# A change to a kernel

A Trainium2 kernel in raw Bass. Each change is traced through the code before it is run; then its result is given, and at the end why.

## The inputs

From the reference program:

~~~python
D_MODEL = 1024
BATCH = 1
SEQ = 256
DEPTH = 2
GRID_W = 64
CTX_LEN = 256
EPS = 1e-6
NEG_INF = -1e30
NA_HEADS = 8
NA_HEAD_DIM = 64
NA_WIDTH = NA_HEADS * NA_HEAD_DIM
NA_KH = 8
NA_KW = 16
SGU_GROUPS = 8
SGU_WIDTH = D_MODEL - NA_WIDTH
SGU_GROUP_DIM = SGU_WIDTH // SGU_GROUPS
SGU_CHUNK = 128
HYB_IN = 3 * NA_WIDTH + 2 * SGU_WIDTH
RET_HEADS = 8
RET_QK_DIM = D_MODEL // RET_HEADS
RET_V_DIM = 2 * RET_QK_DIM
RET_QK_WIDTH = RET_HEADS * RET_QK_DIM
RET_V_WIDTH = RET_HEADS * RET_V_DIM
RET_CHUNK = 128
RET_IN = 2 * RET_QK_WIDTH + 2 * RET_V_WIDTH
ROPE_BASE = 10000.0
D_FF = 2816
CONV_W = 3
N_EVEN = (DEPTH + 1) // 2
N_ODD = DEPTH // 2
N_META = 16
A_HEADS = 4
A_WIDTH = D_MODEL
A_HEAD_DIM = A_WIDTH // A_HEADS
A_CHUNK = 64
B_WIDTH = D_MODEL
B_BLOCKS = 8
B_BLOCK_DIM = B_WIDTH // B_BLOCKS
B_CONV = 4
LRU_C = 8.0
C_HEADS = D_MODEL // 128
C_QK_DIM = D_MODEL // (2 * C_HEADS)
C_V_DIM = 2 * C_QK_DIM
ROT_DIM = C_QK_DIM // 4
ROPE_THETA = 500000.0
Q_BLOCK = 128
def setup_inputs(seed=0):
    out = dict(first_inputs(seed))
    for name, value in second_inputs(seed + 1).items():
        if name != "x":
            out[name + "_2"] = value
    return out
def setup_inputs(seed=0):
    import zlib
    import numpy as np
    out = dict(_drawn_inputs(seed))
    spreads = {}
    factors = {'na_rpb': 21.572,
     'ffn_conv_b': 3.295,
     'lru_conv_b_2': 3.748,
     'lru_b_r_2': 64.0,
     'lru_b_i_2': 63.764,
     'c_lambda_2': 8.0,
     'c_subln_2': 3.688}
    for name, (base, spread) in spreads.items():
        noise = np.random.default_rng([zlib.crc32(name.encode()), seed]).standard_normal(out[name].shape)
        drawn = base * np.exp(spread * noise) if base else spread * noise
        out[name] = __import__('jax').numpy.asarray(drawn.astype(out[name].dtype))
    for name, factor in factors.items():
        out[name] = (out[name] * factor).astype(out[name].dtype)
    return out
~~~

## The kernel

This version passes the check below. Parts that the changes do not touch are left out, as marked.

~~~python
from contextlib import ExitStack
import math
import numpy as np
import concourse.bass as bass
from concourse import mybir
F32 = mybir.dt.float32
F32R = mybir.dt.float32r
ALU = mybir.AluOpType
ACT = mybir.ActivationFunctionType
AX = mybir.AxisListType
P = 128
D = 1024
DC = D // P
SEQ = 256
CTX = 256
META = 16
T1 = CTX + SEQ
# ... lines 18 to 29 left out
    at, n = {}, 0
# ... lines 31 to 36 left out
        at[name] = n
# ... lines 38 to 74 left out
    half, before = {"act": 0, "dve": 0}, None
    for p in projections:
        p.slot0, p.tile0, p.freed0 = slot, tile, freed[p.freed_by]
        owner += [(p.freed_by, p.freed0 + s + 1) for s in range(p.n)]
        p.bank_of = [owner[slot + s - 2] if slot + s >= 2 else None for s in range(min(2, p.n))]
        p.solo_of, p.halves = [], []
        before = before if p.solo else None
        for s in range(p.n if p.solo else 0):
            p.solo_of.append(before or owner[(slot + s - 1) // 2 * 2])
            half[p.freed_by] += 1
            p.halves.append(half[p.freed_by])
            before = (p.freed_by, half[p.freed_by], freed[p.freed_by] + s + 1)
        slot, tile = slot + p.n, tile + p.n * p.tiles
        freed[p.freed_by] += p.n
        p.last = False
        p.next = None
        p.peel = p.freed0 < 2 or p.name in ("ffn0_in0", "mlp0_in0")
    for p, q in zip(projections, projections[1:]):
        p.next = q
    return {p.name: p for p in projections}
class Step:
    def __init__(self, p, i, b):
        self.p, self.i, self.b = p, i, b
        self.s = b if i is None else 2 * i + b
    def parity(self, ahead=0):
        return (self.p.slot0 + self.b + ahead) % 2
    def turn(self, ahead=0):
        n = (self.p.slot0 + self.b + ahead) // 2
        return n if self.i is None else self.i + n
    def tile(self, c):
        return self.p.tile0 + self.s * self.p.tiles + c + 1
def each_slot(eng, p, body, peel=False, after=None):
    if after:
        for s in range(p.n):
            body(Step(p, None, s))
            after(s)
        return
    first = min(2, p.n) if p.peel or peel else 0
    pairs = (p.n - 1 - first) // 2
    if pairs < 2:
        pairs = 0
    for s in range(first):
        body(Step(p, None, s))
    if pairs:
        with eng.Fori(0, pairs) as i:
            for b in range(2):
                body(Step(p, i, first + b))
    for s in range(first + 2 * pairs, p.n):
        body(Step(p, None, s))
def stack_kernel(nc, t, out, layers):
    proj = _number(layers)
    ctx = ExitStack()
    with ctx:
        base = 16512
        def at(name, shape, offset, dt=F32):
            assert offset + 4 * int(np.prod(shape[1:])) <= 229344 - base, name
            return nc.alloc_sbuf_tensor_at(name, shape, dt, offset=base + offset)
        KB = 1024
        w_raw = at("w_raw", [P, 2, SLOT], 0)
        w_hi = at("w_hi", [P, 2, SLOT], 16 * KB, F32R)
        w_lo = at("w_lo", [P, 2, SLOT], 32 * KB, F32R)
        X = at("X", [P, DC, T1], 48 * KB)
        HB = 4352 * 4
        h0 = 64 * KB
        c0 = h0 + 2 * HB
        at_const = [c0]
        def const(name, shape):
            t = at(name, shape, at_const[0])
            at_const[0] += (4 * int(np.prod(shape[1:])) + 31) // 32 * 32
            return t
        vec = const("vec", [P, NVEC])
        ident = const("ident", [P, P])
        ones = const("ones", [P, P])
        swap_ret = const("swap_ret", [P, P])
        swap_c = const("swap_c", [P, P])
        head_sel = const("head_sel", [P, 4, P])
        one_row = const("one_row", [P, T2])
        rope_ret = const("rope_ret", [P, 2, SEQ])
        cvec = at("cvec", [P, DC, 62], at_const[0])
        rope_c = const("rope_c", [P, 2, T2])
        dist = const("dist", [P, SEQ])
# ... lines 156 to 165 stand in the diff
        sq_acc = at("sq_acc", [P, T1], nt0 + 12 * KB)
        sq = at("sq", [P, 2, T1], nt0 + 2 * KB)
        root = at("root", [P, T1], nt0 + 6 * KB)
        rstd = at("rstd", [P, T1], nt0 + 8 * KB)
        nt = at("nt", [P, 2, T1], nt0 + 10 * KB)
        n32 = at("n32", [P, 2, T1], nt0 + 14 * KB)
        ada_first = [at(f"ada_first{i}", [P, SLOT], o) for i, o in enumerate(
            (nt0 + 18 * KB, A + 50 * KB, A, A + 8 * KB, A + 16 * KB, A + 24 * KB, A + 34 * KB, A + 42 * KB))]
        ada_ring = at("ada_ring", [P, 2, SLOT], nt0 + 18 * KB)
        ada_rows = [at("ada_rows0", [P, 2, 256], A + 32 * KB), at("ada_rows1", [P, 1, 256], h0 + 16 * KB)]
        sq2 = at("sq2", [P, 2, T2], A + 85 * KB)
        sq2_acc = at("sq2_acc", [P, T2], A + 88 * KB)
        root2 = at("root2", [P, T2], A + 90 * KB)
        rstd2 = at("rstd2", [P, T2], A + 92 * KB)
        sq4 = at("sq4", [P, 2, T2], A + 53 * KB)
        root4 = at("root4", [P, T2], A + 58 * KB)
        last = at("last", [P, DC, SEQ], h0)
        F_hi = {T1: at("Fhi512", [P, FFH, T1], A + 16 * KB, F32R), SEQ: at("Fhi256", [P, FFH, SEQ], A + 16 * KB, F32R),
                T2: at("Fhi272", [P, MLH, T2], A + 16 * KB, F32R)}
        F_lo = {T1: at("Flo512", [P, FFH, T1], A + 38 * KB, F32R), SEQ: at("Flo256", [P, FFH, SEQ], A + 38 * KB, F32R),
                T2: at("Flo272", [P, MLH, T2], A + 38 * KB, F32R)}
        cgu = at("cgu", [P, 2, 2, T1], A + 60 * KB)
        sg = at("sg", [P, 2, T1], A + 68 * KB)
        hid = at("hid", [P, 2, T1], A + 72 * KB)
        hid2 = at("hid2", [P, 2, 2, T2], A + 72 * KB)
        g_sb = at("g_sb", [P, 4, T1], A + 16 * KB)
        u_sb = at("u_sb", [P, 4, T1], A + 52 * KB)
        v_sb = at("v_sb", [P, 4, 512], A)
        k_sb = at("k_sb", [P, 4, T1], A + 24 * KB)
        q_sb = at("q_sb", [P, 4, T1], A + 32 * KB)
        rpb = at("rpb", [P, 8, 6, GRID_W], A + 40 * KB)
        sgu_w = at("sgu_w", [P, 8, P], A + 52 * KB)
        sgu_b = at("sgu_b", [P, 4, P], A + 56 * KB)
        gT = at("gT", [P, 4, 512], A + 62 * KB)
        sgu_x = at("sgu_x", [P, 512], A + 70 * KB)
        s_sb = at("s_sb", [P, 2, 2, T1], A + 8 * KB)
        pT = at("pT", [P, 2, 2, 4, SEQ], A + 60 * KB)
        SG_hi, SG_lo = at("SGhi", [P, 4, T1], A + 16 * KB, F32R), at("SGlo", [P, 4, T1], A + 52 * KB, F32R)
        AT_hi, AT_lo = at("AThi", [P, 4, T1], A + 32 * KB, F32R), at("ATlo", [P, 4, T1], A + 24 * KB, F32R)
        rk = at("rk", [P, 8, T1], A)
        ro = at("ro", [P, 8, 2, SEQ], A)
        rv = at("rv", [P, 4, 2048], A + 16 * KB)
        rv_out = at("rv_out", [P, 4, 2048], A + 16 * KB, F32R)
        r_ctx = at("r_ctx", [P, 2, SEQ], A + 88 * KB)
        rq = at("rq", [P, 8, SEQ], A + 48 * KB)
        rg = at("rg", [P, 16, SEQ], A + 56 * KB)
        r_dist = at("r_dist", [P, 2, 2, SEQ], A + 72 * KB)
        r_dec = [at(f"r_dec{i}", [P, 4, SEQ], A + (76 + 4 * i) * KB) for i in range(2)]
        r_rope = at("r_rope", [P, 2, 2, SEQ], A + 80 * KB)
        r_e = at("r_e", [P, 2, SEQ], A + 84 * KB)
        r_rs = at("r_rs", [P, 2, SEQ], A + 86 * KB)
        r_sq = at("r_sq", [P, 2, SEQ], A + 90 * KB)
        qk = at("qk", [P, 16, T2], A)
        AB_hi, AB_lo = at("ABhi", [P, 8, T2], A, F32R), at("ABlo", [P, 8, T2], A + 8 * 4 * T2, F32R)
        vF = at("vF", [P, 8, T2], A + 17 * KB)
        og = at("og", [P, 8, T2], A + 26 * KB)
        xb = at("xb", [P, 8, T2], A + 35 * KB)
        gate = at("gate", [P, 8, T2], A + 44 * KB)
        vT = at("vT", [P, 3, D], A + 53 * KB)
        l_t1 = at("l_t1", [P, 2, T2], A + 78 * KB - 256)
        IF = at("IF", [P, 12, T2], A + 65 * KB)
        c_mask = at("c_mask", [P, 2, T2], A + 80 * KB)
        lru_w = at("lru_w", [P, 2, 8, P], A + 84 * KB)
        m0, m1 = h0 + 8 * 4 * T2, h0 + HB + 8 * 4 * T2
        m_Dk = at("m_Dk", [P, 3, T2], m0)
        m_P = at("m_P", [P, 3, T2], m0 + 12 * T2)
        m_E = at("m_E", [P, T2], m0 + 24 * T2)
        m_ad = at("m_ad", [P, T2], m0 + 28 * T2)
        m_h = at("m_h", [P, 2, T2], m1)
        m_sqr = at("m_sqr", [P, 2, T2], m1 + 8 * T2)
        m_rt = at("m_rt", [P, 2, T2], m1 + 16 * T2)
        l_e2 = at("l_e2", [P, 2, T2], m1 + 24 * T2)
        cq = at("cq", [P, 8, T2], A)
        ck = at("ck", [P, 8, T2], A + 9 * KB)
        cvF = at("cvF", [P, 8, T2], A + 18 * KB)
        cvT = at("cvT", [P, 3, D], A + 27 * KB)
        c_sb = at("c_sb", [P, 3, 2, T2], A + 39 * KB)
        cP = at("cP", [P, 2, 3, SEQ], A + 46 * KB)
        c_rope = at("c_rope", [P, 2, 2, T2], A + 53 * KB)
        co = at("co", [P, 4, SEQ], A + 58 * KB)
        csq = at("csq", [P, 2, SEQ], A + 62 * KB)
        crt = at("crt", [P, 4, SEQ], A + 64 * KB)
        c_table = at("c_table", [P, 2, T2], A + 69 * KB)
        wk = ctx.enter_context(nc.psum_tensor("wk", [P, 4, 512], F32))
        acc = ctx.enter_context(nc.psum_tensor("acc", [P, 4, 512], F32))
        sems = {}
        def sem(name):
            sems[name] = ctx.enter_context(nc.semaphore(name))
            return sems[name]
        w_loaded = [sem("w_loaded0"), sem("w_loaded1")]
        hi_done, lo_done = sem("w_hi_done"), sem("w_lo_done")
        acc_ready = sem("acc_ready")
        freed = {"act": sem("acc_freed_act"), "dve": sem("acc_freed_dve")}
# ... lines 259 to 438 left out
        def act_ada_pair(act, i):
# ... lines 440 to 442 left out
            act.activation(ada_rows[0][:, i % 2, :], wk[:, 1 + i % 2, 0:256], ACT.Copy).then_inc(ada_staged, 1)
        def act_ada(act, first, last):
            for s in range(first, last):
                n, a, b, _ = ada_group(s - ADA_FIRST)
                act.wait_ge(ada_used, s + 1)
                if s - ADA_FIRST == b - 1:
                    if n >= 1:
                        act.wait_ge(ada_done, ADA_PAIRS + n)
                    act.activation(ada_rows[1][:, 0, :], wk[:, 2, 0:256], ACT.Copy).then_inc(ada_staged, 1)
# ... lines 452 to 454 left out
        def pe_ada_first(pe):
            pe.wait_ge(s_cvec, 1)
            for i in range(ADA_PAIRS):
# ... lines 458 to 465 left out
                for c in range(2):
                    o = wk[:, 3, 0:32].rearrange("p (j x) -> p j x", j=2)[:, :, 4 * i + 2 * c:4 * i + 2 * c + 2]
                    mm = pe.matmul(o, ada_rows[0][:, i % 2, c * P:(c + 1) * P],
# ... lines 469 to 478 left out
        def pe_ada_close(pe, g):
# ... lines 480 to 483 left out
            for c in range(2):
                o = wk[:, 3, x:x + 4 * w].rearrange("p (j x) -> p j x", x=4)[:, :, 2 * c:2 * c + 2]
                mm = pe.matmul(o, ada_rows[1][:, 0, c * P:(c + 1) * P], V("pad", 0, 2 * w).rearrange("p (j s) -> p j s", s=2),
# ... lines 487 to 502 left out
        def dve_plain(dve, name, after=None):
# ... lines 504 to 586 left out
        def act_norm(act, j, meanwhile=None, between=None):
# ... lines 588 to 602 left out
            for c in range(DC):
# ... lines 604 to 611 left out
                act.activation(H_hi[n][:, c, 0:n], n32[:, c % 2, 0:n], ACT.Copy).then_inc(hhi_ready, 1)
        def dve_norm(dve, j, meanwhile=None):
# ... lines 614 to 619 left out
            def lo(c):
                dve.wait_ge(hhi_ready, DC * j + c + 1)
                dve.tensor_tensor(H_lo[n][:, c, 0:n], n32[:, c % 2, 0:n], H_hi[n][:, c, 0:n].bitcast(F32),
# ... lines 623 to 631 left out
        def act_scaled(act, j, c):
# ... lines 633 to 643 left out
            act.activation(H_hi[T2][:, c, 0:n], x, ACT.Identity, scale=NORMS[j][3](0, c)).then_inc(hhi_ready, 1)
        def dve_scaled(dve, j, c):
            n = WIDTH[j]
            dve.wait_ge(hhi_ready, DC * j + c + 1)
            dve.scalar_tensor_tensor(H_lo[T2][:, c, 0:n], X[:, c, T1 - n:T1], NORMS[j][3](0, c),
                                     H_hi[T2][:, c, 0:n].bitcast(F32), ALU.mult, ALU.subtract).then_inc(h_ready, 1)
# ... lines 650 to 694 left out
        def act_first_norm(act):
            def hi(i):
# ... lines 697 to 704 left out
                for c in (2 * i, 2 * i + 1):
                    act.wait_ge(n32_ctx, c + 1)
                    act.wait_ge(n32_ready, c + 1)
                    act.activation(H_hi[T1][:, c, :], n32[:, c % 2, :], ACT.Copy).then_inc(hhi_ready, 1)
# ... lines 709 to 725 left out
        def dve_first_norm(dve):
# ... lines 727 to 741 left out
            for i in range(4):
# ... lines 743 to 755 left out
                for c in (2 * i, 2 * i + 1):
                    dve.wait_ge(hhi_ready, c + 1)
                    dve.tensor_tensor(H_lo[T1][:, c, :], n32[:, c % 2, :], H_hi[T1][:, c, :].bitcast(F32),
# ... lines 759 to 849 left out
        def act_ffn_in(act, layer, half, after=None):
# ... lines 851 to 965 left out
        def pe_ffn(pe, layer, half, j, after_in=None, after_out=None):
            n = proj[ffn_name(layer, half, "in")].T
            f0 = (2 * layer + half) * FFH
            project(pe, ffn_name(layer, half, "in"), lambda k: H_hi[n][:, k, :], lambda k: H_lo[n][:, k, :],
# ... lines 970 to 1003 left out
        def dve_copy_tokens(dve, name, dst, after=None):
# ... lines 1005 to 1578 left out
        def dve_add(dve, name, after=None, meanwhile={}, scaled=None):
# ... lines 1580 to 1615 left out
        def pe_mlp(pe, layer, j):
            for half in range(2):
                g0 = (2 * layer + half) * MLH
                n = (T2, SEQ)[layer]
                project(pe, f"mlp{layer}_in{half}", lambda k: H_hi[T2][:, k, 0:n], lambda k: H_lo[T2][:, k, 0:n],
# ... lines 1621 to 1945 left out
        def act_lru(act):
# ... lines 1947 to 1952 left out
            for i in range(4):
                act.wait_ge(l_h, 3 * i + 3)
                act.activation(H_hi[T2][:, 8 + 2 * i:10 + 2 * i, :], XC[:, 2 * i:2 * i + 2, :], ACT.Copy).then_inc(l_hi, 1)
# ... lines 1956 to 1982 left out
        def dve_lru(dve, link):
# ... lines 1984 to 1993 left out
            def low(i):
                dve.wait_ge(l_hi, i + 1)
                dve.tensor_tensor(H_lo[T2][:, 8 + 2 * i:10 + 2 * i, :], XC[:, 2 * i:2 * i + 2, :],
                                  H_hi[T2][:, 8 + 2 * i:10 + 2 * i, :].bitcast(F32), ALU.subtract).then_inc(l_lo, 1)
# ... lines 1998 to 2112 left out
        def pe_c_stage(pe, x_hi, x_lo):
            for s in range(C_OUT):
                project(pe, C_SLOTS[s], x_hi, x_lo, need=h_need(pe, 6) if s == 0 else None, fill=lambda _, j, s=s: pe_c(pe, s, j, 16))
            project(pe, "c_outa", lambda k: H_hi[T2][:, 8 + k, 0:SEQ], lambda k: H_lo[T2][:, 8 + k, 0:SEQ],
# ... lines 2117 to 2119 left out
            project(pe, "c_outb", lambda k: H_hi[T2][:, 12 + k, 0:SEQ], lambda k: H_lo[T2][:, 12 + k, 0:SEQ],
# ... lines 2121 to 2164 left out
        def act_c_hi(act, h):
            act.wait_ge(c_fin, 2 * h + 2)
            act.activation(H_hi[T2][:, 8 + h, 0:SEQ], co[:, h % 4, :], ACT.Copy).then_inc(c_hi, 1)
# ... lines 2168 to 2280 left out
        def dve_c_lo(dve, h):
            dve.wait_ge(c_hi, h + 1)
            dve.tensor_tensor(H_lo[T2][:, 8 + h, 0:SEQ], co[:, h % 4, :], H_hi[T2][:, 8 + h, 0:SEQ].bitcast(F32),
# ... lines 2284 to 2529 left out
        def _(pe):
            pe_first_norm(pe)
            pe_ada_first(pe)
            hyb = (lambda k: H_hi[T1][:, k, :], lambda k: H_lo[T1][:, k, :])
# ... lines 2534 to 2558 left out
            ret = (lambda k: H_hi[T1][:, k, LAT:T1], lambda k: H_lo[T1][:, k, LAT:T1])
# ... lines 2560 to 2572 left out
            second = (lambda k: H_hi[T2][:, k, :], lambda k: H_lo[T2][:, k, :])
# ... lines 2574 to 2583 left out
            project(pe, "ab_out1", lambda k: H_hi[T2][:, 8 + k, :], lambda k: H_lo[T2][:, 8 + k, :],
# ... lines 2585 to 2692 left out
    at = np.arange(8)[None, None, :, None, None] * 465 + rows * 31 + cols
# ... lines 2694 to 2706 left out
~~~

## The check

Each version is built for the chip and then run in the instruction-level simulator with its race detector on. The run must end, and the outputs must be finite and agree with the reference within bounds. A version can fail by a data race, a semaphore race, a deadlock, NaN or inf, wrong values, a read of memory that it has not written, or a refusal by the build. The simulator fills memory that was never written with NaN and refuses most reads of bytes that still belong to an earlier tile.

## Change 1, to the kernel above

~~~diff
--- before.py
+++ after.py
@@ -156,10 +156,10 @@
         mod = const("mod", [P, 2, 48, 2])
         gains = const("gains", [P, 2, 4, 2, DC])
         tiny = const("tiny", [P, 96])
-        A = at_const[0]
-        H_hi = {T1: at("Hhi512", [P, DC, T1], h0, F32R), SEQ: at("Hhi256", [P, 16, SEQ], h0, F32R),
+        A = (at_const[0] + 127) // 128 * 128 + 64
+        H_hi = {T1: at("Hhi512", [P, DC, T1], h0 + 64, F32R), SEQ: at("Hhi256", [P, 16, SEQ], h0 + 64, F32R),
                 T2: at("Hhi272", [P, 16, T2], h0, F32R)}
-        H_lo = {T1: at("Hlo512", [P, DC, T1], h0 + HB, F32R), SEQ: at("Hlo256", [P, 16, SEQ], h0 + HB, F32R),
+        H_lo = {T1: at("Hlo512", [P, DC, T1], h0 + HB + 64, F32R), SEQ: at("Hlo256", [P, 16, SEQ], h0 + HB + 64, F32R),
                 T2: at("Hlo272", [P, 16, T2], h0 + HB, F32R)}
         Y = at("Y", [P, DC, T1], A)
         nt0 = A + 60 * KB - 256
~~~

### Trace

1. Hunk list.
 - `A` changes from `at_const[0]` to that value rounded up to 128, plus 64. Every buffer written as `A + ...`, and `nt0` with it, moves by one common amount.
 - `Hhi512` and `Hhi256` start 64 bytes later, at `h0 + 64`; `Hhi272` stays at `h0`.
 - `Hlo512` and `Hlo256` start at `h0 + HB + 64`; `Hlo272` stays.
 - No semaphore, PSUM bank, shape or loop is altered.

2. Does the move of `A` change overlaps among A-based buffers? All share the shift, so their mutual distances are unchanged. Below them are the constants, which end at `at_const[0]`, and the new `A` is at least 64 bytes above that. The bottom is safe. The new offset stays a multiple of 4, as a 4-byte dtype needs.

3. Does the top still fit? The limit is 229344 - 16512 = 212832. The `w_raw` region gives SLOT = 16384/(2*4) = 2048 if it fills its 16 KB. Then `ada_ring` ends at A + 60*1024 - 256 + 18*1024 + 16384 = A + 96000, and A may be at most 116832. The constants start at c0 = 65536 + 34816 = 100352. Without `vec` they add 512*4 + 2048 + 1088 + 2048 + 2176 + 1024 + 768 + 512 + 384 = 12096. So the old A is 112448 plus the size of `vec`. NVEC is in a left-out part, so the total cannot be formed. Growth lies between 64 and 160 bytes, since constants are rounded to 32. A refusal is possible but not shown.

4. Do the shifted H tensors stay in their own halves? HB = 17408. `Hhi512` holds 8*512*4 = 16384 bytes and now covers h0+64 to h0+16448. `Hhi256` holds 16*256*4 = 16384, the same range. Both end before h0+17408, where the low half starts. `Hlo512` ends at h0+HB+16448, below c0 = h0+2*HB. No constant is touched, and X ends at 64 KB = h0.

5. What else lives in the 1024 bytes between 16384 and 17408 of the high half? One line is `at("ada_rows1", [P, 1, 256], h0 + 16 * KB)`. It covers h0+16384 to h0+17408. Before the change `Hhi512` ended exactly at h0+16384, so the two were disjoint. Now h0+16384 to h0+16448 belongs to both. In elements, flat H index 4080 to 4095 is `H_hi[T1][:, 7, 496:512]`, and it shares bytes with `ada_rows[1][:, 0, 0:16]`. The low half has no such neighbour in the printed placements.

6. Are both live together? The first norm fills H with `act.activation(H_hi[T1][:, c, :], n32[:, c % 2, :], ACT.Copy)`; c = 0 covers h0+64 to h0+2112, c = 3 covers h0+6208 to h0+8256, and c = 7 covers h0+14400 to h0+16448. PE order is `pe_first_norm`, `pe_ada_first`, then the projections with `hyb = (lambda k: H_hi[T1][:, k, :], ...)`. The first ADA pairs use `ada_rows[0]`. Later slots, from ADA_FIRST on, use `ada_rows[1]` at the end of each group: `act.activation(ada_rows[1][:, 0, :], wk[:, 2, 0:256], ACT.Copy).then_inc(ada_staged, 1)`. The first group's slots are interleaved with the projection matmuls, and H must survive across those slots. The exact call sites are left out.

7. Does some wait order that write against PE reads of chunk 7? The ScalarE write waits for `ada_used >= s + 1`, and from the second group on for `ada_done >= ADA_PAIRS + n`. The second protects the previous contents of `ada_rows[1]` from its PE reader in `pe_ada_close`. Neither names a reader of H. Matmuls complete in program order, so H reads issued before the `ada_used` increment are covered. A projection matmul issued after it, reading `H_hi[T1][:, 7, :]` before `pe_ada_close` waits for staging, is not. ScalarE and TensorE are independent without a semaphore between them. For the first group only `ada_used` is waited for. So the write of 64 bytes per partition can meet a projection read of columns 496 to 511.

8. If a schedule happened to separate them, the values would still be lost: H would hold modulation rows in 16 token columns while `H_lo` holds the residue of the true value. The remaining hyb slots would use wrong operands. That is a second failure from the same overlap.

9. Does the T2 buffer, left unshifted, bring anything? `Hhi272` fills all 17408 bytes and already aliased the other H views. `m0` = h0+8704 is exactly the end of its chunk 7, unchanged. `last` ends at h0+8192, within the first half. The change of alias at transitions between norms depends on left-out waits, and is weaker than the overlap in step 5.

10. Weighing: the certain fact is the 64-byte overlap of `Hhi512` with `ada_rows1`, with ScalarE writing one while TensorE still reads the other during the first layer. An unordered access should be reported before the output comparison. Wrong values are the runner-up, and a space refusal stays open through NVEC. The forecast is a data race.

Verdict before the run: it fails with a data race (chance of passing: 6 in 100).

### Result

The version read memory that it had not written, or went out of bounds.

~~~text
RuntimeError: Attempt to read data for sbuf tensor Hhi512_67 (id: 24) accessed memory that's potentially conflicting with
  - ada_rows1_90 (line 131, 
~~~

## Trying a fix

Step 5 already found this fault. The message names a read of `Hhi512_67` against `ada_rows1_90` and is cut after line 131; both tensors cover h0+16384 to h0+16448. The staging row must move up by 64 bytes, so the shifted H views stay.

~~~diff
--- before.py
+++ after.py
@@ -173,5 +173,5 @@
             (nt0 + 18 * KB, A + 50 * KB, A, A + 8 * KB, A + 16 * KB, A + 24 * KB, A + 34 * KB, A + 42 * KB))]
         ada_ring = at("ada_ring", [P, 2, SLOT], nt0 + 18 * KB)
-        ada_rows = [at("ada_rows0", [P, 2, 256], A + 32 * KB), at("ada_rows1", [P, 1, 256], h0 + 16 * KB)]
+        ada_rows = [at("ada_rows0", [P, 2, 256], A + 32 * KB), at("ada_rows1", [P, 1, 256], h0 + 16 * KB + 64)]
         sq2 = at("sq2", [P, 2, T2], A + 85 * KB)
         sq2_acc = at("sq2_acc", [P, T2], A + 88 * KB)
~~~

`ada_rows1` now covers h0+16448 to h0+17472. `Hhi512` ends at the first address and `Hlo512` starts at the second, so both stay disjoint from it, as do the 256-wide views. The new risk is its last 64 bytes, which lie in chunk 0 of `Hlo272`. Modulation rows are likely finished before that view is written. No count or total grows, so a pass is expected unless the move of `A` hid another fault. Chance of passing: 86 in 100.

The patched version passed the check.

The run confirms that moving `ada_rows1` up by 64 bytes is enough for the simulator's check; the patched version was not run on a chip. The patch cures the overlap, adds no wait and keeps the whole change. The row's last 64 bytes now lie in `Hlo272` instead of `Hhi272`. That the rows are finished before that view is written is a guess at left-out lines, and the pass does not prove it.

## Why change 1 failed

The deciding rule comes from the check's statement: most reads of bytes that still belong to an earlier tile are refused. It goes by which tensor holds the bytes when they are read, and a wait between the row's write and the read of H does not give them back to H. Before the change the high view ended exactly where the staging row began, and that placement protected both.

On a chip both names would be the same bytes, so a row write over live H would likely feed modulation rows into 16 token columns. That is not run.

The trace in hindsight. Steps 5 and 6 reached the real overlap, and step 5's arithmetic holds. Step 10 went wrong: "An unordered access should be reported before the output comparison." It weighed a race, wrong values and a refusal for space, and never asked about ownership, though the stated check refuses such a read without needing an unordered pair.

Step 7 supposed a projection read between the `ada_used` increment and `pe_ada_close`; no printed line places it there. Step 10 then called this overlap in time certain, though the printed lines show only the overlap in address.

Step 8 had the more useful fact: the bytes are overwritten even under full ordering. Step 3 left space open; the patched version keeps the same `A`, so it fits.

To carry over. When a fixed-offset SBUF tensor is shifted, recompute its range against every tensor that the new range can reach, whatever base that tensor is placed from. If a differently named tensor shares bytes that are still to be read, weigh the checker's ownership rule before a race.
